# A change to a kernel

A Trainium2 kernel in Tile. Each change is traced through the code before it is run; then its result is given, and at the end why.

## The inputs

From the reference program:

~~~python
D_MODEL = 1024
BATCH = 1
SEQ = 512
DEPTH = 2
D_MIX = D_MODEL
D_SGU = D_MIX // 2
SGU_GROUPS = 4
SGU_GROUP_DIM = D_SGU // SGU_GROUPS
CHUNK = 128
D_ATTN = D_MIX - D_SGU
N_HEADS = 4
HEAD_DIM = D_ATTN // N_HEADS // 2
V_HEAD_DIM = 2 * HEAD_DIM
ROT_DIM = HEAD_DIM // 4
ROPE_THETA = 500000.0
Q_BLOCK = 128
D_FF = 2816
CONV_WIDTH = 3
EPS = 1e-6
D_IN = 2 * D_SGU + 3 * D_ATTN
_first_inputs = first_inputs
_narrow_inputs = first_inputs
DEPTH_2 = 1
D_RNN = D_MODEL // 2
RNN_BLOCKS = 8
RNN_BLOCK = D_RNN // RNN_BLOCKS
CONV_WIDTH_2 = 4
LRU_C = 8.0
N_HEADS_2 = 8
HEAD_DIM_2 = 64
N_KV = 2
REP = N_HEADS_2 // N_KV
D_ATT = N_HEADS_2 * HEAD_DIM_2
CMP_LEN = 32
CMP_STRIDE = 16
CMP_HIDDEN = 256
SLC_BLOCK = 64
SLC_TOPK = 16
WINDOW = 512
Q_BLOCK_2 = 64
D_FF_2 = 4 * D_MODEL
NEG = -1e30
FORCED = 1e4
_drawn_inputs = setup_inputs
def setup_inputs(seed=0):
    out = dict(first_inputs(seed))
    for name, value in second_inputs(seed + 1).items():
        if name != "x":
            out[name + "_2"] = value
    return out
def setup_inputs(seed=0):
    import zlib
    import numpy as np
    out = dict(_drawn_inputs(seed))
    spreads = {}
    factors = {'ada_b_2': 4.934,
     'conv_b_2': 7.848,
     'lru_ba_2': 64.0,
     'lru_bx_2': 24.291,
     'cmp_pos_k_2': 8.0,
     'cmp_pos_v_2': 3.628,
     'norm_rnn_out_2': 4.921,
     'norm_att_out_2': 4.714,
     'post_norm_mix_2': 3.405,
     'pre_norm_mlp_2': 3.27,
     'post_norm_mlp_2': 3.619}
    for name, (base, spread) in spreads.items():
        noise = np.random.default_rng([zlib.crc32(name.encode()), seed]).standard_normal(out[name].shape)
        drawn = base * np.exp(spread * noise) if base else spread * noise
        out[name] = __import__('jax').numpy.asarray(drawn.astype(out[name].dtype))
    for name, factor in factors.items():
        out[name] = (out[name] * factor).astype(out[name].dtype)
    return out
~~~

## The kernel

This version passes the check below. Parts that the changes do not touch are left out, as marked.

~~~python
import concourse.bass as bass
import concourse.tile as tile
from concourse import mybir
import numpy as np
F32 = mybir.dt.float32
F32R = mybir.dt.float32r
I32 = mybir.dt.int32
AF = mybir.ActivationFunctionType
ALU = mybir.AluOpType
AX = mybir.AxisListType
PSUM = bass.MemoryType.PSUM
P = 128
S = 512
D = 1024
KD = D // P
NT = S // P
EPS = 1e-6
BIG = 1e30
DEPTH = 2
FF = 2816
NFF = FF // P
GROUPS = ((0, 8), (8, 16), (16, 22))
# ... lines 23 to 25 left out
NCMP = 31
SCALE = 0.125
LAM_INIT = [0.8 - 0.6 * float(np.exp(-0.3 * l)) for l in range(DEPTH)]
SLOPES = [float(np.float32(2.0 ** (-(h + 1)))) for h in range(HEADS2)]
OFFS = (0, 512, 896, 1152)
TRI = 1280
def _fm(w):
    k, m = w.shape
    return w.reshape(k // P, P, m // P, P).transpose(2, 1, 0, 3).reshape(m // P, P, (k // P) * P)
def _tm(w, step):
    k, n = w.shape
    return w.reshape(k // P // step, step, P, n).transpose(0, 2, 1, 3).reshape(k // P // step, P, step * n)
def _cols(v):
    return np.asarray(v).reshape(-1, P).T
def _layout(i):
# ... lines 41 to 45 left out
    for l in range(DEPTH):
# ... lines 47 to 65 left out
        vec[f"cb{l}"] = _cols(g["conv_b"][l])
    vec["final_norm"] = _cols(g["final_norm"])
    vec["c"] = _cols(g["c_2"][0])
    vec["ada_b"] = _cols(g["ada_b_2"][0])
# ... lines 70 to 85 left out
    vec["sign"] = sign
    at, n0 = {}, 0
    for n, v in vec.items():
        at[n] = n0
        n0 += v.shape[1]
    out["vec"] = np.concatenate(list(vec.values()), axis=1)
    out["ada"] = g["ada_w_2"][0].reshape(2, 512, 48, P).transpose(2, 0, 3, 1)
    w = g["w_in_2"][0]
    out["w_gr"] = _fm(w[:, 0:512])
    out["w_xr"] = _fm(w[:, 512:1024])
    out["w_q2"] = _fm(w[:, 1024:1536])
    out["w_kc"] = _fm(w[:, 1536:1664])
    out["w_vc"] = _fm(w[:, 1664:1792])
    out["w_ks"] = _fm(w[:, 1792:1920])
    out["w_kw"] = _fm(w[:, 2048:2176])
    out["w_vv"] = _tm(np.concatenate([w[:, 1920:2048], w[:, 2176:2304], w[:, 2304:2328]], axis=1), 2)
    z = np.zeros((4, P, 2, P), np.float32)
    for c, n in enumerate("ax"):
        b = g[f"lru_w{n}_2"][0]
        for t in range(4):
            z[t, 0:64, c, 0:64] = b[2 * t]
            z[t, 64:128, c, 64:128] = b[2 * t + 1]
    out["lru"] = z.reshape(4, P, 256)
    for n in "kv":
        out[f"c1_{n}"] = g[f"cmp_w1_{n}_2"][0].reshape(4, 4, P, 256).transpose(0, 2, 1, 3).reshape(4, P, 1024)
        w2 = g[f"cmp_w2_{n}_2"][0].reshape(2, P, 64).transpose(1, 0, 2)
        out[f"c2_{n}"] = np.concatenate([w2, w2], axis=2).reshape(P, 256)
    w = g["w_out_2"][0]
    out["w_o2r"] = _fm(w[0:512]).reshape(4, 2, P, 512).transpose(0, 2, 1, 3).reshape(4, P, 1024)
    out["w_o2a"] = _fm(w[512:1024]).reshape(4, 2, P, 512).transpose(0, 2, 1, 3).reshape(4, P, 1024)
    out["w_f1"] = _fm(g["w_ff1_2"][0])
    out["w_f2"] = _fm(g["w_ff2_2"][0])
    return {n: np.ascontiguousarray(v) for n, v in out.items()}, at
STEPS = ("k1 a0 a1 v0 k2 k3 a2 a3 b03 b34 v1 n0 u0 u1 u2 u3 s0 s1 s2 s3 y0 y1 y2 y3 y4 y5 y6 "
         "y7")
H1, H2 = 6, 6
DENSE = ("b0 q1 b1 w0 h0 w1 c0 p0 h1 c1 x0 t0 q2 x1 q3 l0 l1 x2 p1 x3 t1 l2 g0 o0 l3 g1 o1 g2 o2 g3 o3 f0 n0 "
         "r0 r1 r2 r3")
PIECES = (13, 13, 13, 12) + (7,) * 10 + (9, 3)
ONE_BANKS = (3, 2, 2, 1)
ONE = dict(X=16, V=8, QK=12, p=8, pt=8, rp=4, OT=4, vt=4, u=4)
def program(tc, a, at, out):
    nc = tc.nc
    count = [0]
    def nm(s):
        count[0] += 1
        return f"{s}_{count[0]}"
    import contextlib
    with contextlib.ExitStack() as ctx:
        const = ctx.enter_context(tc.tile_pool(name="const", bufs=1))
        wp = ctx.enter_context(tc.tile_pool(name="weights", bufs=3))
        scope = {}
        def enter(stack, name, banks, **bufs):
            scope["pool"] = stack.enter_context(tc.tile_pool(name=name, bufs=1, reuse_waits="tile"))
            scope["bufs"] = bufs
            scope["ps"] = stack.enter_context(tc.tile_pool(name="ps_" + name, bufs=1, space=PSUM, reuse_waits="tile"))
            scope["banks"] = dict(zip(("mm", "sc", "tr", "o"), banks))
        def tl(shape, dt, tag, bufs=None):
            return scope["pool"].tile(shape, dt, tag=tag, name=nm(tag), bufs=bufs or scope["bufs"][tag])
        def bank(tag="mm"):
            return scope["ps"].tile([P, 512], F32, tag=tag, name=nm(tag), bufs=scope["banks"][tag])
        def t2(tag, dt=F32R):
            return tl([P, 512], dt, tag)
        def wide(tag, n=512):
            return tl([P, 528], F32, tag)[:, :n]
        def small(n, tag, bufs):
            return tl([P, 16], F32, tag, bufs)[:, :n]
        def sqt():
            return wp.tile([P, 512], F32, tag="sq", name=nm("sq"), bufs=2)
        def ctile(shape, name, dt=F32):
            return const.tile(shape, dt, name=name, tag=name)
        V, A, G = nc.vector, nc.scalar, nc.gpsimd
        class Tensor:
            pinned = False
            def matmul(self, *args, **kw):
                self.keep(nc.tensor.matmul(*args, **kw))
            def transpose(self, *args, **kw):
                self.keep(nc.tensor.transpose(*args, **kw))
            def keep(self, i):
                if self.pinned:
                    tc.keep_in_program_order(i)
        T = Tensor()
        latest = [None]
        act = [None]
        def tt(e, o, i0, i1, op):
            i = e.tensor_tensor(o, i0, i1, op=op)
            if e is V:
                latest[0] = i
        def stt(o, i0, s, i1, op0, op1, **kw):
            latest[0] = V.scalar_tensor_tensor(o, i0, s, i1, op0, op1, **kw)
        def here():
            return tc.issue_after(latest[0].ins)
        def gscale(o, i, s, plus=0.0):
            G.tensor_scalar(o, i, s, plus, op0=ALU.mult, op1=ALU.add)
        def fr(ap):
            return ap.bitcast(F32)
# ... lines 182 to 186 left out
        nc.sync.dma_start(vec[:, KD:], a["vec"][:, KD:])
        def col(n, j=0, w=1):
            return vec[:, at[n] + j:at[n] + j + w]
        ident = ctile([P, P], "ident")
        ones = ctile([P, P], "ones")
        G.memset(ones, 1.0)
        G.affine_select(out=ident, in_=ones, pattern=[[1, P]], base=0, channel_multiplier=-1,
                        compare_op=ALU.is_equal, fill=0.0)
        eps = ctile([P, 2], "eps")
# ... lines 196 to 199 left out
        AHEAD = 260
        HALVES = slice(0, 256), slice(256, 512)
        dram = ctx.enter_context(tc.tile_pool(name="parts", bufs=1, space=bass.MemoryType.DRAM))
        PARKED = ([("w_ks", 0), ("w_q2", 0), ("w_kw", 0), ("w_kc", 0), ("w_vc", 0)] +
# ... lines 204 to 206 left out
        def park_steps():
            for n, i in PARKED:
                d = parts[n, i] = dram.tile([2, P, 1024], F32, name=nm("parts"), tag=f"{n}{i}")
                for z in range(2):
                    c = slice(512 * z, 512 * z + 512)
                    lo, hi = t2("pt"), t2("pt")
                    nc.sync.dma_start(fr(lo), a[n][i][:, c])
                    with tc.issue_after(act[0].ins):
                        A.copy(hi, fr(lo))
                    tt(G, lo, fr(lo), fr(hi), ALU.subtract)
                    nc.sync.dma_start(d[0][:, c], fr(hi))
# ... lines 218 to 220 left out
        def prep(src, n=1024):
            if isinstance(src, tuple):
                d = parts.pop(src)
                with tc.high_priority(offset=AHEAD):
                    hi = wp.tile([P, 1024], F32R, tag="whi", name=nm("whi"), bufs=3)
                    nc.sync.dma_start(fr(hi), d[0])
                    lo = wp.tile([P, 1024], F32R, tag="wlo", name=nm("wlo"), bufs=3)
                    nc.sync.dma_start(fr(lo), d[1])
                return hi, lo
            with tc.high_priority(offset=AHEAD):
                raw = wp.tile([P, 1024], F32, tag="raw", name=nm("raw"), bufs=3)
                nc.sync.dma_start(raw[:, :n], src)
                hi = wp.tile([P, 1024], F32R, tag="whi", name=nm("whi"), bufs=3)
                gscale(hi[:, :n], raw[:, :n], 1.0)
                lo = wp.tile([P, 1024], F32R, tag="wlo", name=nm("wlo"), bufs=3)
                tt(V, lo[:, :n], raw[:, :n], fr(hi[:, :n]), ALU.subtract)
            return hi, lo
        def mm3(o, sh, sl, mh, ml, first, last):
            T.matmul(o, sh, mh, start=first, stop=False)
            T.matmul(o, sh, ml, start=False, stop=False)
            T.matmul(o, sl, mh, start=False, stop=last)
        def fm_k(o, w, X, kk, k, nk):
            c = slice(kk * P, kk * P + P)
            mm3(o, w[0][:, c], w[1][:, c], X[k][0], X[k][1], k == 0, k == nk - 1)
        def fm_group(srcs, X, tags):
            ws = [prep(s) for s in srcs]
            os = [bank(t) for t in tags]
            for k in range(KD):
                for o, w in zip(os, ws):
                    fm_k(o, w, X, k, k, KD)
            return os
        def fm(src, X, tag="mm"):
            return fm_group([src], X, [tag])[0]
        def split_scaled(src, gcol, tag):
            hi, lo = t2(tag), t2(tag)
            A.activation(hi, src, AF.Copy, scale=gcol)
            stt(lo, src, gcol, fr(hi), ALU.mult, ALU.subtract)
            return hi, lo
        def split(src, tag):
            hi, lo = t2(tag), t2(tag)
            A.copy(hi, src)
            tt(V, lo, src, fr(hi), ALU.subtract)
            return hi, lo
        class Sums:
            def __init__(self, total, temp=sqt, acc=None, fast=1):
                self.temp, self.fast = temp, total - fast
                self.acc = acc() if acc else wp.tile([P, 512], F32, tag="acc", name=nm("acc"), bufs=2)
                self.n = 0
            def add(self, write, ts=slice(0, 512)):
                self.n += ts.start == 0
                if self.n == 1:
                    write(self.acc)
                    return
                t = self.temp()[:, ts]
                write(t)
                tt(V if self.n > self.fast else G, self.acc[:, ts], self.acc[:, ts], t, ALU.add)
            def square(self, src, scale=1.0, ts=slice(0, 512)):
                self.add(lambda t: A.activation(t, src, AF.Square, scale=scale), ts)
        def columns(o, groups, tiles=range(NT)):
            todo = [(q.acc, c + n, t) for q, c in groups for n, t in enumerate(tiles)]
            for i, (p, c, t) in enumerate(todo):
                T.matmul(o[:, c:c + 1], p[:, t * P:t * P + P], ones[:, 0:1], start=i == 0, stop=i == len(todo) - 1)
        def rstd_col(o, src, n):
            A.activation(o, src, AF.Sqrt, bias=eps, scale=1.0 / n)
            V.reciprocal(o, o)
        def rstd_newton(o, src, n, tag):
            w = src.shape[-1]
            x, t, y = (small(w, tag, 6) for _ in range(3))
            V.tensor_scalar(x, src, 1.0 / n, EPS, op0=ALU.mult, op1=ALU.add)
            V.tensor_scalar(y.bitcast(I32), x.bitcast(I32), -0.5, 1597463007.0, op0=ALU.mult, op1=ALU.add)
            c = 1.0
            for _ in range(3):
                tt(V, t, y, y, ALU.mult)
                tt(V, t, t, x, ALU.mult)
                stt(y, t, 3.0 / (c * c), y, ALU.subtract, ALU.mult)
                c = -0.5 * c * c * c
            V.tensor_scalar(o, y, c, None, op0=ALU.mult)
        def spread(c, tag, o=None):
            n = c.shape[-1]
            o = bank(tag)[:, 0:n * P] if o is None else o
            for t in range(n):
                T.transpose(o[:, t * P:t * P + P], c[:, t:t + 1].to_broadcast([P, P]), ident)
            return o
        def norm_row(sums, tag):
            o = bank(tag)
            columns(o, [(sums, 0)])
            c = small(NT, "rc", 3)
            rstd_col(c, o[:, 0:NT], D)
            return c, spread(c, tag)
        def row():
            return tl([P, 512], F32, "R", 2)
# ... lines 312 to 314 left out
        def ada_steps():
            for j in range(48):
                for z in range(2):
                    raw = t2("vt", F32)
                    nc.sync.dma_start(raw, a["ada"][j, z])
                    stt(raw, raw, 1.0, silu_row[z], ALU.mult, ALU.mult, accum_out=ms[:, 48 * z + j:48 * z + j + 1])
                yield
            tt(V, mod, ms[:, 0:48], ms[:, 48:96], ALU.add)
            tt(V, mod, mod, col("ada_b", 0, 48), ALU.add)
        ada_it = ada_steps()
        def ada():
            with here():
                next(ada_it)
        stack = contextlib.ExitStack()
# ... lines 329 to 355 left out
        def rows(tag="p"):
            x, y, z = (t2(tag, F32) for _ in range(3))
            return [y[:, 384:512], z[:, 0:256], y[:, 0:384], x]
        def stacked(dst, top, bottom):
            nc.sync.dma_start(fr(dst[0:64]), fr(top))
            nc.sync.dma_start(fr(dst[64:128]), fr(bottom))
        def doubled(hi, lo, tag):
            out = []
            for m in range(2):
                ks = t2(tag), t2(tag)
                for k, w in zip(ks, (hi, lo)):
                    stacked(k, w[64 * m:64 * m + 64], w[64 * m:64 * m + 64])
                out.append(ks)
            return out
        def softmax(qs, ks, bias, p, mn, Z, z0):
            for _ in softmax_steps(qs, ks, bias, p, mn, Z, z0):
                pass
# ... lines 373 to 383 left out
        def transposed(p, j):
            o = bank("tr")
            n = 512 - P * j
            for i in range(j, NT):
                T.transpose(o[:, (i - j) * P:(i - j + 1) * P], p[i][:, j * P:j * P + P], ident)
            hi, lo = t2("pt")[:, :n], t2("pt")[:, :n]
            A.copy(hi, o[:, :n])
            tt(V, lo, o[:, :n], fr(hi), ALU.subtract)
            return hi, lo
# ... lines 393 to 418 left out
        def mixer(l, X, sums, on_h):
            li = LAM_INIT[l]
            CR, SR = tl([P, 512], F32, "CR", 1), tl([P, 512], F32, "SR", 1)
            tables(CR, SR)
            def rope(o):
                raw, sh = wide("rp"), wide("rp")
                A.copy(raw, o)
                V.stream_shuffle(sh, raw, shuf)
                tt(V, raw, o, CR, ALU.mult)
                tt(G, sh, sh, SR, ALU.mult)
                tt(G, raw, raw, sh, ALU.add)
                return raw
            def q_of(o):
                r = rope(o)
                hi, lo = t2("rp"), t2("rp")
                A.activation(hi, r, AF.Copy, scale=-SCALE)
                stt(lo, r, -SCALE, fr(hi), ALU.mult, ALU.subtract)
                qs = [t2("QK"), t2("QK")]
                for m in range(2):
                    stacked(qs[m], *(w[64 * m:64 * m + 64] for w in (hi, lo)))
                return qs
            def k_of(o):
                r = rope(o)
                hi, lo = t2("rp"), t2("rp")
                A.copy(hi, r)
                tt(V, lo, r, fr(hi), ALU.subtract)
                return doubled(hi, lo, "QK")
            def qk(hd):
                return q_of(fm(a[f"w_q{l}"][hd], X)), k_of(fm(a[f"w_k{l}"][hd], X))
            OT, Y = [], [None] * 8
            SL = small(16, "SL", 1)
            def attend(hd, qs, ks):
# ... lines 451 to 473 left out
                OT.append(ot)
            def subln(h0, h1):
                c = SL[:, 4 * h0:4 * h1]
                rstd_newton(c, c, P, "nw")
                for hd in range(h0, h1):
                    tt(V, OT[hd], OT[hd], spread(SL[:, 4 * hd:4 * hd + 4], "o"), ALU.mult)
# ... lines 480 to 482 left out
            R = row()
# ... lines 484 to 496 left out
            VA = []
# ... lines 498 to 524 left out
            VT = []
# ... lines 526 to 553 left out
            U = {}
            def gate_u(g):
                o = fm(a[f"w_u{l}"][g], X)
                U[g] = t2("u", F32)
                tt(V, U[g], o, R, ALU.mult)
                A.activation(U[g], U[g], AF.Gelu_apprx_tanh)
            def sgu(g):
                x = bank()
                d = slice(g * P, g * P + P)
                for c in range(NT):
                    T.matmul(x[:, c * P:c * P + P], VT[c][:, d], ws[:, d], start=True, stop=True)
                y = wide("rp")
                b = bs[:, d].unsqueeze(1).to_broadcast([P, 4, P])
                stt(y.rearrange("p (c q) -> p c q", c=4), x.rearrange("p (c q) -> p c q", c=4), col(f"sgu_norm{l}", g),
                    b, ALU.mult, ALU.add)
                tt(G, U[g], y, U[g], ALU.mult)
            QK = {0: qks}
            def do(step):
                c, z = step[0], int(step[1])
                if c == "a":
                    attend(z, *QK.pop(z))
# ... lines 575 to 581 left out
                elif c == "b":
                    subln(z, int(step[2]))
                elif c == "n":
                    gate_norm()
# ... lines 586 to 589 left out
                elif c == "y":
                    Y[z] = split(U[z], "QK") if z < 4 else split_scaled(OT[z - 4], sub, "V")
            for step in STEPS.split():
                do(step)
            for m0, m1, tag in ((0, 3, "mm"), (3, 5, "sc"), (5, 6, "mm"), (6, 7, "mm"), (7, 8, "mm")):
                for m, o in zip(range(m0, m1), fm_group([a[f"w_o{l}"][m] for m in range(m0, m1)], Y, [tag] * (m1 - m0))):
                    tt(V, h[:, m, :], o, h[:, m, :], ALU.add)
                    on_h(m)
        HID = ["V"] * 4 + ["QK"] * 5 + ["OT"] * 2 + ["u"] * 2
        def ffn(l, X, sums, on_h):
            R = row()
            hid = {}
            def conv(o, j):
                t = wide("p", 514)
                G.memset(t[:, 0:2], 0.0)
                tt(V, t[:, 2:514], o, R, ALU.mult)
                y = wide("p")
                A.activation(y, t[:, 0:512], AF.Identity, bias=col(f"cb{l}", j), scale=col(f"cw{l}0", j))
                stt(y, t[:, 1:513], col(f"cw{l}1", j), y, ALU.mult, ALU.add)
                stt(y, t[:, 2:514], col(f"cw{l}2", j), y, ALU.mult, ALU.add)
                return y
            def finish(j, og, ov):
                g = conv(og, j)
                act[0] = A.activation(g, g, AF.Silu)
                v = conv(ov, NFF + j)
                tt(G, g, g, v, ALU.mult)
                hid[j] = split(g, HID[j % len(HID)])
            def up(j, then=None):
                os = fm_group([a[f"w_{n}{l}"][j] for n in "gv"], X, [("mm", "sc", "tr")[j % 3]] * 2)
                if then:
                    then()
                finish(j, *os)
            def down(g0, g1, last):
                n = g1 - g0
                steps = [(m, slice(0, 512)) for m in range(KD)]
                if last and l == DEPTH - 1:
                    steps[H1:] = [(m, ts) for ts in HALVES for m in range(H1, KD)]
                wd = {}
                for i, (m, ts) in enumerate(steps):
                    if ts.start == 0:
                        wd[m] = prep(a[f"w_d{l}"][m][:, g0 * P:g1 * P], n * P)
                    w = wd[m]
                    o = bank(("mm", "sc", "tr")[i % 3])
                    for k in range(n):
                        c = slice(k * P, k * P + P)
                        mm3(o[:, ts], w[0][:, c], w[1][:, c], hid[g0 + k][0][:, ts], hid[g0 + k][1][:, ts],
                            k == 0, k == n - 1)
                    tt(V, h[:, m, ts], o[:, ts], h[:, m, ts], ALU.add)
                    if not last:
                        ada()
                    if last:
                        on_h(m, ts) if l == DEPTH - 1 else on_h(m)
            def stats():
                _, Rp = norm_row(sums, "o")
                A.copy(R, Rp)
            silu_row[:] = wide("rp"), wide("rp")
            for z in range(2):
                A.copy(silu_row[z], spread(silu_c[:, 4 * z:4 * z + 4], "o"))
            for j in range(22):
                up(j, None if j else stats)
                if 2 <= j < 10:
                    ada()
                for _ in range((2 + (j in (13, 16, 19))) * (j > 9)):
                    next(park_it, None)
                if j == 9:
                    down(*GROUPS[0], False)
                if j == 17:
                    down(*GROUPS[1], False)
            if l == DEPTH - 1:
                next(ada_it, None)
            down(*GROUPS[2], True)
        class Next:
            def __init__(self, gain):
                self.gain, self.X, self.sums = gain, {}, Sums(KD)
            def __call__(self, m):
                self.X[m] = split_scaled(h[:, m, :], col(self.gain, m), "X")
                self.sums.square(h[:, m, :])
        nx = Next("attn_norm0")
        for m in range(KD):
            if m > 0:
                nc.sync.dma_start(h[:, m, :], a["x"][:, m, :])
            nx(m)
        fin = [None, None]
        def last(m, ts=slice(0, 512)):
            if m == 0:
                fin[0], fin[1] = (Sums(KD, fast=2) for _ in range(2))
            fin[0].square(h[:, m, ts], ts=ts)
            fin[1].square(h[:, m, ts], col("final_norm", m), ts=ts)
        for l in range(DEPTH):
            n2 = Next(f"ffn_norm{l}")
            mixer(l, nx.X, nx.sums, n2)
            nx = Next(f"attn_norm{l + 1}") if l + 1 < DEPTH else None
            ffn(l, n2.X, n2.sums, nx or last)
        stack.close()
        stack = contextlib.ExitStack()
        enter(stack, "two", (2, 2, 2, 2), X=16, K=8, qt=2, VV=4, QS=8, PC=2, ATT=4, RNN=4, XR=4, q4=1, p=6, pt=4, lr=6, bi=1, cp=1, base=1)
        c12 = ctile([P, 24], "c12")
        def modulated(X, ts, T8, gains, shift, temp):
            for k in range(KD):
                t = temp()[:, ts]
                stt(t, h[:, k, ts], gains[:, k:k + 1], T8, ALU.mult, ALU.mult)
                if ts.start == 0:
                    X.append((t2("X"), t2("X")))
                hi, lo = (w[:, ts] for w in X[k])
                A.activation(hi, t, AF.Identity, bias=shift[:, k:k + 1])
                stt(lo, t, shift[:, k:k + 1], fr(hi), ALU.add, ALU.subtract)
        def rstd_half(o, v):
            A.activation(o, v, AF.Sqrt, scale=1.0 / D)
            V.reciprocal(o, o)
        G1 = ctile([P, KD], "G1")
        stt(G1, mod[:, 8:16], 1.0, col("pre_norm_mix", 0, KD), ALU.add, ALU.mult)
        tt(V, G1, G1, col("final_norm", 0, KD), ALU.mult)
        X = []
        for z, ts in enumerate(HALVES):
            o = bank("tr")
            columns(o, [(fin[0], 0), (fin[1], 2)], (2 * z, 2 * z + 1))
            s1, s2 = c12[:, 2 * z:2 * z + 2], c12[:, 4 + 2 * z:6 + 2 * z]
            v, c = c12[:, 8 + 2 * z:10 + 2 * z], c12[:, 12 + 2 * z:14 + 2 * z]
            V.tensor_scalar(v, o[:, 0:2], EPS, EPS * EPS * D, op0=ALU.mult, op1=ALU.add)
            tt(V, v, o[:, 2:4], v, ALU.add)
            rstd_half(c, v)
            V.tensor_copy(s1, o[:, 0:2])
            V.tensor_copy(s2, o[:, 2:4])
            modulated(X, ts, spread(c, "o"), G1, mod[:, 0:8], lambda: t2("qt", F32))
        rstd_col(c12[:, 0:4], c12[:, 0:4], D)
        for _ in range(2):
            tt(V, c12[:, 4:8], c12[:, 4:8], c12[:, 0:4], ALU.mult)
        gp = ctile([P, 3 * KD], "gp")
        stt(gp[:, 0:8], mod[:, 16:24], 1.0, col("post_norm_mix", 0, KD), ALU.add, ALU.mult)
        stt(gp[:, 8:16], mod[:, 40:48], 1.0, col("post_norm_mlp", 0, KD), ALU.add, ALU.mult)
        stt(gp[:, 16:24], mod[:, 32:40], 1.0, col("pre_norm_mlp", 0, KD), ALU.add, ALU.mult)
        base = t2("base", F32)
        G.iota(base, pattern=[[-1, 512]], base=384, channel_multiplier=1, allow_small_or_imprecise_dtypes=True)
        G.affine_select(out=base, in_=base, pattern=[[-1, 512]], base=384, channel_multiplier=1,
                        compare_op=ALU.is_ge, fill=256 * BIG)
        def distances(g):
            b = t2("cp", F32)
            G.iota(b, pattern=[[128, 4], [0, 4], [-16, 32]], base=-31, channel_multiplier=1,
                   allow_small_or_imprecise_dtypes=True)
            bv = b.rearrange("p (i h n) -> p i h n", i=4, h=4)
            for z in range(4):
                gscale(bv[:, :, z, :], bv[:, :, z, :], SLOPES[4 * g + z])
            G.affine_select(out=b, in_=b, pattern=[[128, 4], [0, 4], [-16, 32]], base=-31, channel_multiplier=1,
                            compare_op=ALU.is_ge, fill=BIG)
            return b
        own = ctile([P, 4], "own")
        G.affine_select(out=own, in_=ones[:, 0:4], pattern=[[-32, 4]], base=0, channel_multiplier=1,
                        compare_op=ALU.is_ge, fill=0.0)
        G.affine_select(out=own, in_=own, pattern=[[32, 4]], base=31, channel_multiplier=-1,
                        compare_op=ALU.is_ge, fill=0.0)
        valid = ctile([P, 1], "valid")
        G.affine_select(out=valid, in_=ones[:, 0:1], pattern=[[0, 1]], base=-31, channel_multiplier=1,
                        compare_op=ALU.is_ge, fill=0.0)
        def fm_steps(src):
            w = prep(src)
            o = bank()
            for k in range(KD):
                if k:
                    yield
                fm_k(o, w, X, k, k, KD)
            return o
        def blocks(n):
            o = yield from fm_steps((f"w_{n}c", 0))
            ke = wide("lr", 528).rearrange("p (g t) -> p g t", g=2)
            G.memset(ke[:, :, 256:264], 0.0)
            for g in range(2):
                for r in range(2):
                    A.copy(ke[64 * r:64 * r + 64, g, 0:256], o[64 * g:64 * g + 64, r::2])
            out = []
            for z in range(2):
                af = wide("lr").rearrange("p (e c) -> p e c", c=64)
                for g in range(2):
                    tt(V, af[:, :, 32 * g:32 * g + 32], ke[:, g, 8 * z:8 * z + 256].rearrange("p (n e) -> p e n", e=8),
                       col(f"pos_{n}", 8 * z, 8).unsqueeze(2).to_broadcast([P, 8, 32]), ALU.add)
                ah, al = (tl([P, 8, 66], F32R, "lr") for _ in range(2))
                G.memset(fr(ah[:, :, 64:66]), 0.0)
                G.memset(fr(al[:, :, 64:66]), 0.0)
                A.copy(ah[:, :, 0:64], af)
                tt(V, al[:, :, 0:64], af, fr(ah[:, :, 0:64]), ALU.subtract)
                out.append((ah, al))
            CK["kv".index(n)] = out
            yield
        def gelu(x, t):
            A.activation(t, x, AF.Square)
            V.tensor_scalar(t, t, 0.044715, 1.0, op0=ALU.mult, op1=ALU.add)
            tt(V, t, t, x, ALU.mult)
            A.activation(t, t, AF.Tanh, scale=float(np.sqrt(2.0 / np.pi)))
            V.tensor_scalar(t, t, 0.5, 0.5, op0=ALU.mult, op1=ALU.add)
            tt(V, x, x, t, ALU.mult)
        HV = {}
        def compress(n):
            xs = CK["kv".index(n)]
            o = bank()
            for c in range(4):
                w = prep(a[f"c1_{n}"][c])
                for q in range(4):
                    e = 4 * c + q
                    m = slice(256 * q, 256 * q + 256)
                    ah, al = xs[e // 8]
                    mm3(o[0:66, 0:256], ah[:, e % 8, :], al[:, e % 8, :], w[0][:, m], w[1][:, m], e == 0, e == 15)
                    if e % 2 and e < 15:
                        yield
            w3 = wide("lr")
            hid, g = w3[0:64, 0:256], w3[0:64, 256:512]
            A.copy(hid, o[0:64, 0:256])
            gelu(hid, g)
            HV[n] = hid
            yield
        def turned_hidden(n):
            hid = HV[n]
            o = bank("tr")
            for z in range(2):
                T.transpose(o[:, 64 * z:64 + 64 * z], hid[:, z * P:z * P + P], ident[0:64, 0:64])
            hh, hl = (wide("lr").bitcast(F32R) for _ in range(2))
            if n == "k":
                hh, hl, ov = hh[:, 0:128], hl[:, 0:128], o[:, 0:128]
                A.copy(hh, ov)
                tt(V, hl, ov, fr(hh), ALU.subtract)
            else:
                ov = o[:, 0:128].rearrange("p (c n) -> p c n", n=32).unsqueeze(2).to_broadcast([P, 4, 4, 32])
                hv, lv = (q.rearrange("p (c r n) -> p c r n", r=4, n=32) for q in (hh, hl))
                A.copy(hv, ov)
                tt(V, lv, ov, fr(hv), ALU.subtract)
            HV[n] = hh, hl, prep(a[f"c2_{n}"], 256)
            yield
        def compressed_kv(n):
            hh, hl, w = HV[n]
            o = bank("tr")
            if n == "k":
                for z in range(2):
                    m, c = slice(64 * z, 64 * z + 64), slice(z * P, z * P + P)
                    mm3(o[:, 0:64], w[0][:, c], w[1][:, c], hh[:, m], hl[:, m], z == 0, z == 1)
                kc = tl([P, 128], F32R, "kc", 1)
                kv = kc.rearrange("p (g e n) -> p g e n", g=2, e=2)
                ov = o[:, 0:64].rearrange("p (g n) -> p g n", g=2)
                A.copy(kv[:, :, 0, :], ov)
                tt(V, kv[:, :, 1, :], ov, fr(kv[:, :, 0, :]), ALU.subtract)
                CK[0] = kc
                yield
                return
            CK[1] = []
            for g in range(2):
                ov = o[:, 64 * g:64 + 64 * g]
                for z in range(2):
                    m, c = slice((2 * z + g) * P, (2 * z + g) * P + P), slice(z * P, z * P + 64)
                    mm3(ov, hh[:, m], hl[:, m], w[0][:, c], w[1][:, c], z == 0, z == 1)
                v = tl([P, 128], F32R, "vc", 2)
                A.copy(v[:, 0:64], ov)
                tt(V, v[:, 64:128], ov, fr(v[:, 0:64]), ALU.subtract)
                vz = tl([P, 4, 128], F32R, "vz", 2)
                tt(G, vz, fr(v).unsqueeze(1).to_broadcast([P, 4, 128]), own.unsqueeze(2).to_broadcast([P, 4, 128]), ALU.mult)
                CK[1].append(vz)
            yield
        first = {}
        def project_first(names):
            ws = [prep(src) for src in names.values()]
            os = [bank(t) for t in ("mm", "mm", "sc")]
            for ts in HALVES:
                for k in range(KD):
                    for o, w in zip(os, ws):
                        c = slice(k * P, k * P + P)
                        mm3(o[:, ts], w[0][:, c], w[1][:, c], X[k][0][:, ts], X[k][1][:, ts], k == 0, k == KD - 1)
            first.update(zip(names, os))
        def keys(src):
            o = first.pop(src)
            hi, lo = t2("qt"), t2("qt")
            A.copy(hi, o)
            tt(V, lo, o, fr(hi), ALU.subtract)
            return doubled(hi, lo, "K")
        QS = {}
        def queries(m):
            o = first.pop(m) if m in first else (yield from fm_steps(("w_q2", m)))
            hi, lo = t2("qt"), t2("qt")
            A.activation(hi, o, AF.Copy, scale=-SCALE)
            stt(lo, o, -SCALE, fr(hi), ALU.mult, ALU.subtract)
            for z in range(2):
                q = t2("QS")
                stacked(q, hi[64 * z:64 * z + 64], lo[64 * z:64 * z + 64])
                QS[2 * m + z] = q
            yield
        PC, TURNED = {}, []
        def compressed(g):
            KC = CK[0]
# ... lines 873 to 896 left out
            tt(G, pv, pv, Z.unsqueeze(2).to_broadcast([P, 16, 32]), ALU.mult)
            PC[g] = p
            yield
        def turned(g):
            p = PC[g]
            o = bank()
            for i in range(NT):
                T.transpose(o[:, i * P:i * P + P], p[:, i * P:i * P + P], ident)
            PC[g] = split(o, "PC")
            TURNED.append(g)
            yield
        ATT = [None] * 4
        asum = Sums(4)
        OUT = {}
        def bias_of(hd):
            b = t2("bi", F32)
            gscale(b, base, SLOPES[hd])
            return b
        PR, DONE = {}, []
        def scores(hd, b):
            g = hd // 4
            mn, Z = (small(4, "sa", 8) for _ in range(2))
            p = rows()
            if b == 0:
                BI[hd] = bias_of(hd)
            n = 0
            for _ in softmax_steps(QS[hd], KS[b][g], BI[hd], p, mn, Z, 0):
                n += 1
                if n < 4:
                    yield
            V.reciprocal(Z, Z)
            tt(V, Z, Z, gates[:, :, 8 + 8 * b + hd], ALU.mult)
            for i in (3, 2, 1, 0):
                gscale(p[i], p[i], Z[:, i:i + 1])
            PR[hd, b] = p
            yield
        def values(hd, b):
            g = hd // 4
            p = PR.pop((hd, b))
            d = slice((2 * b + g) * P, (2 * b + g) * P + P)
            todo = []
            def product():
                j, (ph, pl) = todo.pop(0)
                if b + j == 0:
                    OUT[hd] = bank("o")
                n = slice(P * j, 512)
                T.matmul(OUT[hd][:, n], VV[j][:, d], ph, start=b + j == 0, stop=False)
                T.matmul(OUT[hd][:, n], VV[j][:, d], pl, start=False, stop=False)
            for j in range(NT):
                todo.append((j, transposed(p, j)))
                yield
                if j:
                    product()
                    yield
            product()
            if b:
                DONE.append(hd)
            yield
        def combine(hd):
            g, z = hd // 4, hd % 4
            o = OUT.pop(hd)
            T.matmul(o, CK[1][g][:, z, :], PC[g][0], start=False, stop=False)
            T.matmul(o, CK[1][g][:, z, :], PC[g][1], start=False, stop=True)
            if hd % 2 == 0:
                ATT[hd // 2] = t2("ATT", F32)
            t = ATT[hd // 2][64 * (hd % 2):64 * (hd % 2) + 64]
            A.copy(t, o[64:128])
            tt(V, t, o[0:64], t, ALU.add)
            if hd % 2 == 1:
                asum.square(ATT[hd // 2])
        RNN, XR = {}, {}
        rsum = Sums(4)
        LR = {}
        def gate_rnn(m):
            o = yield from fm_steps(("w_gr", m))
            x = RNN[m] = t2("RNN", F32)
            A.copy(x, o)
            t = wide("lr")
            A.activation(t, x, AF.Square)
            gscale(t, t, 0.044715, 1.0)
            tt(G, t, t, x, ALU.mult)
            A.activation(t, t, AF.Tanh, scale=float(np.sqrt(2.0 / np.pi)))
            stt(x, t, 1.0, x, ALU.add, ALU.mult)
            yield
        def lru_in(m):
            o = yield from fm_steps(("w_xr", m))
            t = wide("lr", 516)
            G.memset(t[:, 0:3], 0.0)
            A.copy(t[:, 3:515], o)
            y = t2("XR", F32)
            A.activation(y, t[:, 0:512], AF.Identity, bias=col("conv_b", m), scale=col("conv_w0", m))
            for j in range(1, 4):
                stt(y, t[:, j:j + 512], col(f"conv_w{j}", m), y, ALU.mult, ALU.add)
            XR[m] = y
            yield
        def lru_gates(m):
            y = XR[m]
            xh, xl = (wide("lr").bitcast(F32R) for _ in range(2))
            A.copy(xh, y)
            tt(V, xl, y, fr(xh), ALU.subtract)
            w = prep(a["lru"][m], 256)
            gt = []
            for z in range(2):
                o = bank()
                c = slice(z * P, z * P + P)
                mm3(o, w[0][:, c], w[1][:, c], xh, xl, True, True)
                gt.append(wide("lr"))
                A.activation(gt[z], o, AF.Tanh, bias=hb[:, 4 * z + m:4 * z + m + 1], scale=0.5)
            if m % 2 == 0:
                LR["q"] = tl([P, 2, 512], F32, "q4")
            aa, q = t2("qt", F32), LR["q"][:, m % 2, :]
            A.activation(aa, gt[0], AF.Exp, bias=nsp4[:, m:m + 1], scale=nsp4[:, m:m + 1])
            A.activation(q, gt[0], AF.Tanh, bias=sp4[:, m:m + 1], scale=sp4[:, m:m + 1])
            A.activation(gt[0], aa, AF.Square)
            stt(q, gt[0], 1.0, q, ALU.add, ALU.mult)
            stt(y, gt[1], 1.0, y, ALU.add, ALU.mult)
            LR[m] = aa
            if m % 2:
                q = LR["q"]
                A.activation(q, q, AF.Sqrt, scale=0.0625)
                for i in (m - 1, m):
                    z = XR[i]
                    tt(G, z, z, q[:, i % 2, :], ALU.mult)
                    V.tensor_tensor_scan(z, LR[i], z, 0.0, ALU.mult, ALU.add)
            yield
        def lru_out(m):
            tt(G, RNN[m], XR[m], RNN[m], ALU.mult)
            rsum.square(RNN[m])
        Y = [None] * 8
        def half_norm(sums, tiles, gain, k0):
            o = bank("tr")
            columns(o, [(sums, 0)])
            c = small(4, "rc", 3)
            rstd_newton(c, o[:, 0:4], 512, "nw")
            yield
            R = spread(c, "tr")
            for m in range(4):
                tt(V, tiles[m], tiles[m], R, ALU.mult)
                Y[k0 + m] = split_scaled(tiles[m], col(gain, m), "X")
            yield
        def normed():
            R1 = wide("lr")
            A.copy(R1, spread(c12[:, 0:4], "tr"))
            for k in range(KD):
                stt(h[:, k, :], h[:, k, :], col("final_norm", k), R1, ALU.mult, ALU.mult)
            yield
        Z, WR, EARLY = [], {}, []
        def out_part(o, w, k0, m, ts=slice(0, 512), first=True, last=True):
            for k in range(4):
                c = slice((m % 2) * 512 + k * P, (m % 2) * 512 + k * P + P)
                mm3(o[:, ts], w[0][:, c], w[1][:, c], *(q[:, ts] for q in Y[k0 + k]), first and k == 0, last and k == 3)
        def rnn_out(m):
            if m % 2 == 0:
                WR[m // 2] = prep(("w_o2r", m // 2))
            o = bank()
            for k in range(4):
                if k:
                    yield
                c = slice((m % 2) * 512 + k * P, (m % 2) * 512 + k * P + P)
                mm3(o, WR[m // 2][0][:, c], WR[m // 2][1][:, c], *Y[k], k == 0, k == 3)
            Z.append(t2("QS", F32))
            EARLY.append(m)
            A.copy(Z[m], o)
            yield
        project_first({"w_ks": ("w_ks", 0), 0: ("w_q2", 0), "w_kw": ("w_kw", 0)})
        KS = [keys("w_ks")]
        for _ in queries(0):
            pass
        KS.append(keys("w_kw"))
        gates = ctile([P, NT, 24], "gates")
        VV = []
        os = [bank(t) for t in ("mm", "o", "mm", "o")]
        for c in range(4):
            w = prep(a["w_vv"][c], 560)
            for kk in range(2):
                k = 2 * c + kk
                n = slice(280 * kk, 280 * kk + 280)
                for t in range(NT):
                    tok = slice(t * P, t * P + P)
                    mm3(os[t][:, 0:280], X[k][0][:, tok], X[k][1][:, tok], w[0][:, n], w[1][:, n], k == 0, k == KD - 1)
        for t in range(NT):
            v = t2("VV")
            vv = v.rearrange("p (c e) -> p c e", c=4)
            ov = os[t][:, 0:256].rearrange("p (c e) -> p c e", c=4)
            A.copy(vv[:, :, 0:64], ov)
            tt(V, vv[:, :, 64:128], ov, fr(vv[:, :, 0:64]), ALU.subtract)
            A.activation(gates[:, t, :], os[t][:, 256:280], AF.Tanh, scale=0.5)
            VV.append(v)
        V.tensor_scalar(gates, gates, 0.5, 0.5, op0=ALU.mult, op1=ALU.add)
        BI, CK = {}, {}
        step = {"b": lambda z: blocks("kv"[z]), "w": lambda z: compress("kv"[z]), "h": lambda z: turned_hidden("kv"[z]),
                "c": lambda z: compressed_kv("kv"[z]), "p": compressed, "t": turned, "q": queries, "g": gate_rnn,
                "x": lru_in, "l": lru_gates, "r": rnn_out, "f": lambda z: normed(),
                "n": lambda z: half_norm(rsum, RNN, "norm_rnn_out", 0)}
        def pieces(names):
            for n in names.split():
                if n[0] == "o":
                    lru_out(int(n[1]))
                    continue
                yield from step[n[0]](int(n[1]))
        T.pinned = True
        dense = pieces(DENSE)
        units = [(hd, b) for hd in range(8) for b in range(2)]
        for _ in scores(*units[0]):
            next(dense)
        for u, n in enumerate(PIECES):
            ahead = scores(*units[u + 1]) if u + 1 < len(units) else iter(())
            steps = [ahead] * 4 + [values(*units[u])] * 8
            done = 0
            for i, it in enumerate(steps):
                next(it, None)
                while DONE and DONE[0] // 4 in TURNED:
                    combine(DONE.pop(0))
                while done * len(steps) < n * (i + 1):
                    next(dense, None)
                    done += 1
        half = half_norm(asum, ATT, "norm_att_out", 4)
        for n, it in ((5, half), (6, half), (99, None)):
            for _ in range(n):
                next(dense, None)
            if it:
                next(it)
        T.pinned = False
        sums = [Sums(KD, fast=n, temp=lambda: t2("pt", F32), acc=lambda q=q: t2(q, F32))
                for q, n in (("cp", 2), ("bi", 2), ("base", KD))]
        def y_out(o, m, ts):
            g, z = gp[:, m:m + 1], Z[m][:, ts]
            if m in EARLY:
                y = z
                tt(V, y, o[:, ts], y, ALU.add)
            else:
                y = o[:, ts]
            sums[0].square(y, ts=ts)
            sums[1].square(y, g, ts=ts)
            sums[2].add(lambda t: stt(t, y, g, h[:, m, ts], ALU.mult, ALU.mult), ts)
            A.activation(z, y, AF.Copy, scale=g)
        full = slice(0, 512)
        ws = {}
        for i, (m, ts) in enumerate([(m, full) for m in range(H2)] + [(m, ts) for ts in HALVES for m in range(H2, KD)]):
            if m == len(Z):
                Z.append(t2("QS", F32))
            o = bank(("mm", "sc")[i % 2])
            for n in range(m in EARLY, 2):
                if m % 2 == 0 and ts.start == 0:
                    ws[n] = prep(("w_o2" + "ra"[n], m // 2))
                out_part(o, ws[n], 4 * n, m, ts, n == 0 or m in EARLY, n == 1)
            y_out(o, m, ts)
        Rs = []
        cy = tl([P, 16], F32, "cy", 1)
        for z, ts in enumerate(HALVES):
            o = bank("tr")
            columns(o, list(zip(sums, (0, 2, 4))), (2 * z, 2 * z + 1))
            q = 8 * z
            r, u, v, c = (cy[:, q + 2 * i:q + 2 * i + 2] for i in range(4))
            rstd_col(r, o[:, 0:2], D)
            tt(V, u, o[:, 2:4], r, ALU.mult)
            stt(u, o[:, 4:6], 2.0, u, ALU.mult, ALU.add)
            tt(V, u, u, r, ALU.mult)
            tt(V, v, u, c12[:, 4 + 2 * z:6 + 2 * z], ALU.add)
            rstd_col(c, v, D)
            b = bank("o")
            spread(r, None, o=b[:, 0:256])
            spread(c, None, o=b[:, 256:512])
            Rs.append(b)
        X = []
        for z, ts in enumerate(HALVES):
            T3 = {}
            for k in list(range(KD)) + [KD, KD + 1]:
                if k < KD:
                    if z == 0:
                        X.append((t2("X"), t2("X")))
                    T3[k] = t2("pt", F32)[:, ts]
                    tt(V, T3[k], Z[k][:, ts], Rs[z][:, 0:256], ALU.mult)
                    tt(G, h[:, k, ts], h[:, k, ts], T3[k], ALU.add)
                k -= 2
                if k < 0:
                    continue
                t = t2("qt", F32)[:, ts]
                stt(t, h[:, k, ts], gp[:, 16 + k:17 + k], Rs[z][:, 256:512], ALU.mult, ALU.mult)
                hi, lo = (w[:, ts] for w in X[k])
                A.activation(hi, t, AF.Identity, bias=mod[:, 24 + k:25 + k])
                stt(lo, t, mod[:, 24 + k:25 + k], fr(hi), ALU.add, ALU.subtract)
        hid = {}
        HID2 = ["K"] * 3 + ["VV"] * 2 + ["qt", "PC"] + ["XR"] * 2 + ["RNN"] * 2 + ["ATT"] * 2 + ["p"] * 3
        def relu2(j, o):
            r = wide("lr")
            A.activation(r, o, AF.Relu)
            q = wide("lr")
            tt(G, q, r, r, ALU.mult)
            hid[j] = split(q, HID2[j % len(HID2)])
        def ff1(j):
            relu2(j, fm(a["w_f1"][j], X, ("mm", "sc", "tr", "o")[j % 4]))
        y2 = [t2("QS", F32) for _ in range(KD)]
        fsum = Sums(KD, fast=2, temp=lambda: t2("pt", F32))
        def final_rstd(z):
            o = bank("sc")
            columns(o, [(fsum, 0)], (2 * z, 2 * z + 1))
            rstd_col(cy[:, 8 * z:8 * z + 2], o[:, 0:2], D)
        def ff2(g0, g1):
            steps = [(m, full) for m in range(KD)]
            if g1 == 32:
                steps[6:] = [(m, ts) for ts in HALVES for m in (6, 7)]
            ws, os = {}, {}
            for m, ts in steps:
                if ts.start == 0:
                    ws[m] = prep(a["w_f2"][m][:, g0 * P:g1 * P])
                    os[m] = bank(("mm", "sc", "tr", "o")[m % 4])
                w, o = ws[m], os[m]
                tail = g1 == 32 and m == 7 and ts.start
                if tail:
                    final_rstd(0)
                for k in range(8):
                    c = slice(k * P, k * P + P)
                    mm3(o[:, ts], w[0][:, c], w[1][:, c], hid[g0 + k][0][:, ts], hid[g0 + k][1][:, ts], k == 0, k == 7)
                if g0 == 0:
                    A.copy(y2[m], o)
                else:
                    tt(V, y2[m][:, ts], o[:, ts], y2[m][:, ts], ALU.add)
                if g1 == 32:
                    fsum.square(y2[m][:, ts], ts=ts)
                    A.activation(y2[m][:, ts], y2[m][:, ts], AF.Copy, scale=gp[:, 8 + m:9 + m])
# ... lines 1218 to 1222 left out
        for g in range(4):
            ff2(8 * g, 8 * g + 8)
            for j in range(8 * g + 10, min(8 * g + 18, 32)):
                ff1(j)
        Rs = [spread(cy[:, 0:2], "mm")]
        final_rstd(1)
        Rs.append(spread(cy[:, 8:10], "o"))
        for R, ts in zip(Rs, HALVES):
            for m in range(KD):
                t = y2[m][:, ts]
                tt(V, t, t, R, ALU.mult)
                tt(V if m % 3 == 1 else G, h[:, m, ts], h[:, m, ts], t, ALU.add)
                if m % 2:
                    nc.sync.dma_start(out[:, m - 1:m + 1, ts], h[:, m - 1:m + 1, ts])
        stack.close()
def kernel(**inputs):
    import concourse.bacc as _bacc
    from concourse.bass_utils import run_bass_kernel_spmd as _run
    arrays, at = _layout(inputs)
    nc = _bacc.Bacc("TRN2", target_bir_lowering=False, num_devices=1, dynamic_dma_scratch_size=1024)
    a, ins = {}, {}
    for n, v in arrays.items():
        ins[f"in_{n}_dram"] = v
        a[n] = nc.dram_tensor(f"in_{n}_dram", v.shape, mybir.dt.from_np(v.dtype), kind="ExternalInput").ap()
    out = nc.dram_tensor("out_0_dram", (P, KD, S), F32, kind="ExternalOutput").ap()
# ... lines 1248 to 1253 left out
~~~

## The check

Each version is built for the chip and then run in the instruction-level simulator with its race detector on. The run must end, and the outputs must be finite and agree with the reference within bounds. A version can fail by a data race, a semaphore race, a deadlock, NaN or inf, wrong values, a read of memory that it has not written, or a refusal by the build. The simulator fills memory that was never written with NaN and refuses most reads of bytes that still belong to an earlier tile. Tile gives a tile its slot at its first write; tiles of one tag take their slots in the order in which the code first writes them, while other ready work may be reordered; a deadlock over slots is found when the kernel is built. The race detector takes semaphore waits and drains, with what follows from them, as order. Queue order serves between TensorE's matmuls and transposes, except in the row-tile case below; on another engine it does not order a compute instruction's write after an earlier compute instruction's read, whatever the distance. It also counts as data races, when nothing orders them, two engines on one PSUM bank and 32-partition quadrant, reads included; two matmuls from different row tiles of one tiling mode into one bank and quadrant; and two Pool instructions in which different Q7 cores both read or both write the same 16 partitions, the cores being counted from each operand's start partition. A wait on an engine's compute instruction covers its earlier compute instructions. Most reads of SBUF or PSUM bytes last written under another tensor's name are refused, padding included.

## Change 1, to the kernel above

~~~diff
--- before.py
+++ after.py
@@ -119,9 +119,9 @@
 STEPS = ("k1 a0 a1 v0 k2 k3 a2 a3 b03 b34 v1 n0 u0 u1 u2 u3 s0 s1 s2 s3 y0 y1 y2 y3 y4 y5 y6 "
          "y7")
 H1, H2 = 6, 6
-DENSE = ("b0 q1 b1 w0 h0 w1 c0 p0 h1 c1 x0 t0 q2 x1 q3 l0 l1 x2 p1 x3 t1 l2 g0 o0 l3 g1 o1 g2 o2 g3 o3 f0 n0 "
-         "r0 r1 r2 r3")
-PIECES = (13, 13, 13, 12) + (7,) * 10 + (9, 3)
+DENSE = ("b0 q1 w0 b1 h0 q2*4 c0 q2 w1 p0 x0 h1 x1*3 c1 t0 x1 f0 q3 l0 f1 x2 f2 l1 p1 x3 f3 l2 t1 f4 g0 o0 f5 l3 "
+         "g1 o1 f6 g2 o2 f7 g3 o3 n0 r0 r1 r2 r3 r4 r5")
+PIECES = (16, 16, 16, 15) + (8,) * 8 + (7, 1, 5, 6)
 ONE_BANKS = (3, 2, 2, 1)
 ONE = dict(X=16, V=8, QK=12, p=8, pt=8, rp=4, OT=4, vt=4, u=4)
 def program(tc, a, at, out):
@@ -682,7 +682,7 @@
             ffn(l, n2.X, n2.sums, nx or last)
         stack.close()
         stack = contextlib.ExitStack()
-        enter(stack, "two", (2, 2, 2, 2), X=16, K=8, qt=2, VV=4, QS=8, PC=2, ATT=4, RNN=4, XR=4, q4=1, p=6, pt=4, lr=6, bi=1, cp=1, base=1)
+        enter(stack, "two", (2, 2, 2, 2), X=16, K=8, qt=2, VV=4, QS=8, PC=2, ATT=4, RNN=4, XR=4, q4=1, p=6, pt=4, aa=2, lr=6, bi=1, cp=1, base=1)
         c12 = ctile([P, 24], "c12")
         def modulated(X, ts, T8, gains, shift, temp):
             for k in range(KD):
@@ -1004,7 +1004,7 @@
                 A.activation(gt[z], o, AF.Tanh, bias=hb[:, 4 * z + m:4 * z + m + 1], scale=0.5)
             if m % 2 == 0:
                 LR["q"] = tl([P, 2, 512], F32, "q4")
-            aa, q = t2("qt", F32), LR["q"][:, m % 2, :]
+            aa, q = t2("aa", F32), LR["q"][:, m % 2, :]
             A.activation(aa, gt[0], AF.Exp, bias=nsp4[:, m:m + 1], scale=nsp4[:, m:m + 1])
             A.activation(q, gt[0], AF.Tanh, bias=sp4[:, m:m + 1], scale=sp4[:, m:m + 1])
             A.activation(gt[0], aa, AF.Square)
@@ -1034,12 +1034,12 @@
                 tt(V, tiles[m], tiles[m], R, ALU.mult)
                 Y[k0 + m] = split_scaled(tiles[m], col(gain, m), "X")
             yield
-        def normed():
-            R1 = wide("lr")
-            A.copy(R1, spread(c12[:, 0:4], "tr"))
-            for k in range(KD):
-                stt(h[:, k, :], h[:, k, :], col("final_norm", k), R1, ALU.mult, ALU.mult)
-            yield
+        R1 = []
+        def normed(k):
+            if k == 0:
+                R1.append(t2("RNN", F32))
+                A.copy(R1[0], spread(c12[:, 0:4], "tr"))
+            stt(h[:, k, :], h[:, k, :], col("final_norm", k), R1[0], ALU.mult, ALU.mult)
         Z, WR, EARLY = [], {}, []
         def out_part(o, w, k0, m, ts=slice(0, 512), first=True, last=True):
             for k in range(4):
@@ -1086,32 +1086,39 @@
         BI, CK = {}, {}
         step = {"b": lambda z: blocks("kv"[z]), "w": lambda z: compress("kv"[z]), "h": lambda z: turned_hidden("kv"[z]),
                 "c": lambda z: compressed_kv("kv"[z]), "p": compressed, "t": turned, "q": queries, "g": gate_rnn,
-                "x": lru_in, "l": lru_gates, "r": rnn_out, "f": lambda z: normed(),
+                "x": lru_in, "l": lru_gates, "r": rnn_out,
                 "n": lambda z: half_norm(rsum, RNN, "norm_rnn_out", 0)}
         def pieces(names):
+            live = {}
             for n in names.split():
-                if n[0] == "o":
-                    lru_out(int(n[1]))
+                n, _, m = n.partition("*")
+                if n[0] in "of":
+                    (lru_out if n[0] == "o" else normed)(int(n[1]))
                     continue
-                yield from step[n[0]](int(n[1]))
+                it = live.setdefault(n, step[n[0]](int(n[1])))
+                for _ in range(int(m or 99)):
+                    if next(it, 1):
+                        break
+                    yield
         T.pinned = True
         dense = pieces(DENSE)
-        units = [(hd, b) for hd in range(8) for b in range(2)]
+        units = [(0, 0), (1, 0), (0, 1), (1, 1)] + [(hd, b) for hd in range(2, 8) for b in range(2)]
         for _ in scores(*units[0]):
             next(dense)
         for u, n in enumerate(PIECES):
             ahead = scores(*units[u + 1]) if u + 1 < len(units) else iter(())
             steps = [ahead] * 4 + [values(*units[u])] * 8
-            done = 0
-            for i, it in enumerate(steps):
+            done, at_w = 0, 0
+            for it, w in zip(steps, (2, 1, 1, 1, 1, 2, 1, 2, 1, 2, 2, 2)):
                 next(it, None)
                 while DONE and DONE[0] // 4 in TURNED:
                     combine(DONE.pop(0))
-                while done * len(steps) < n * (i + 1):
+                at_w += w
+                while done * 18 < n * at_w:
                     next(dense, None)
                     done += 1
         half = half_norm(asum, ATT, "norm_att_out", 4)
-        for n, it in ((5, half), (6, half), (99, None)):
+        for n, it in ((6, half), (6, half), (99, None)):
             for _ in range(n):
                 next(dense, None)
             if it:
~~~

### Trace

1. The diff, hunk by hunk.
 - `DENSE`/`PIECES`: new order, split names (`q2*4`, `x1*3`), `f0`..`f7`, new `r4 r5`. Counts are (16,16,16,15), eight 8s, then (7,1,5,6).
 - `enter("two", ...)`: new tag `aa=2`; `bi=1` and `p=6` stay.
 - `lru_gates`: `aa` moves from tag `qt` to tag `aa`.
 - `normed(k)`: one slice of `h` per call; R1 now comes from tag `RNN` (4 slots), via a `tr` bank.
 - `pieces`: resumable generators kept in `live`; `o` and `f` take no yield.
 - `units`: now (0,0),(1,0),(0,1),(1,1), then heads 2..7 with both branches each.
 - Pacing weights (2,1,1,1,1,2,1,2,1,2,2,2), sum 18; tail counts become 6, 6, 99.

2. `pieces`. `live.setdefault(n, step[...](...))` builds a fresh generator on the second `q2`, but its body never starts, and the stored one is resumed. A yielded None is falsy, so the loop yields on; exhaustion returns 1 and breaks. `q2*4` runs k=0..3 and the later `q2` runs k=4..7. The accumulation therefore has `start` at k=0 and `stop` at k=7, once each.

3. Does the half-open `q2` or `x1` bank starve `mm` (2 banks)? Between the parts of `q2` stands `c0`, on `tr`. Between the parts of `x1` stand `c1` (`tr`) and `t0` (`bank()`, the second `mm` bank). `split(o, "PC")` inside `t0` empties that bank before `x1` resumes. At most two are open, and each group has its own bank, so no `start` clears another's bits.

4. Tag `lr`, 6 slots, in the new order. `w0` leaves `w3` live. `b1` adds ke, af, ah, al (5 live), then the second af (6 at most, or 5 once the first af is read), and ah and al take the slots of ke and the first af. At the end w3, ah, al, ah, al are live, 5 in all. `h0`: hh takes the free slot, and hl takes that of `w3`, whose last readers are the transposes issued before it. `c0` releases both. After `w1` the four of `b1` go. The printed users fit; any use in `compressed` is left out.

5. Tag `RNN`, 4 slots: R1, RNN[0], RNN[1], RNN[2], then RNN[3] needs the slot of R1. The string reads `... g2 o2 f7 g3 o3`, so the last reader of R1, in `f7`, precedes the write in `g3`. R1 is written by `A.copy(R1[0], spread(...))` at `f0`, ahead of every read. Each h slice is scaled once, k=0..7.

6. Tag `aa`: `l0` and `l1` take two, and the scans at m=1 read both; `l2` and `l3` follow. Two slots suffice. The pool grows by 2 x 2048 = 4096 bytes a partition; the total cannot be formed from the printed parts.

7. `r4 r5`: `rnn_out(4)` calls `prep(("w_o2r", 2))`, which pops the entry. In the tail m=4 is in `EARLY`, so `range(1, 2)` skips n=0 and nothing pops it twice. m=6 still prepares `("w_o2r", 3)`. Z[4] and Z[5] need QS slots of early heads; these pieces come after about 148 dense steps, at the end of the units, when heads 0..5 have been scored.

8. Order of queries against scores: `q1` ends after 16 dense steps, and `scores(2,0)` runs in u=3, after 4+48=52. `q2` ends near 42, and `scores(4,0)` runs in u=7, after 91. No key is missing.

9. `o` banks: OUT[0] opens in u=0 and OUT[1] in u=1, which fills both. Head 0 enters DONE at the end of u=2. OUT[2] opens in u=4, after at least 67 dense steps, while `t0` ends at 64 plus the yields of `p0` (left out). With a few yields `combine(0)` and `combine(1)` come first in program order; the exact count cannot be read.

10. The `units` order against `BI`. `scores` holds:
 `if b == 0: BI[hd] = bias_of(hd)`, and `bias_of` holds `b = t2("bi", F32)`, with `bi=1`: one slot.
 Trips of `scores`:
 - (0,0): BI[0] is written into the only slot.
 - (1,0), in u=0: BI[1] asks for a slot through `gscale(b, base, SLOPES[1])`.
 - (0,1), in u=1: `softmax_steps(..., BI[0], ...)` reads BI[0] again.
 - (1,1), in u=2: reads BI[1].
 Before the change (0,0),(0,1) came together, so every read of BI[0] was issued ahead of the write of BI[1].

11. Can BI[1] get its slot? BI[0] is released only after all its accessors, and `scores(0,1)` is one. That use is later in the program, so the question is whether `scores(0,1)` can be scheduled ahead of the write of BI[1]. Other ready work may be reordered, hence each resource is checked.
 - Tag `p`, 6 slots, three per `rows()`: unit 0 takes three and unit 1 the other three. Tiles of one tag are first written in code order, so the p tiles of (0,1) follow those of (1,0). The body of `softmax_steps` is left out, but `bias` is handed to it with `p`, and the probabilities of (1,0) cannot be complete without BI[1].
 - Slots of `p` for (0,1) come from `values(0,0)`, but first writes still queue behind those of (1,0).
 - PE: `T.pinned = True`, so the matmuls of (1,0) precede those of (0,1). The score results of (1,0) sit in PSUM until the softmax, which needs the bias, drains them. There are only two `sc` banks for four row blocks, if the scores use `sc`.
 - Also pinned: `values(1,0)` transposes p of unit 1, which needs BI[1], and much of the later PE work stands behind it.

12. The cycle: write of BI[1] waits for release of BI[0]; release waits for the softmax of (0,1); that softmax waits for first writes and PE work standing behind (1,0); (1,0) waits for BI[1]. One link on unseen lines is the point inside `softmax_steps` at which the bias is read. Were it late, but no later than the instruction that drains the score banks, the banks and pinned order still hold (0,1) back.

13. For heads 2..7 the branches are adjacent again, so one `bi` slot would serve there. The fault sits only in the first four units.

14. Ranking. The slot cycle over `bi` depends on no timing and is met when the kernel is scheduled at build, before any simulated access. The generators, `RNN`, `aa`, `lr` and `w_o2r` close. The forecast is a deadlock over the single `bi` slot, found at build.

Verdict before the run: it deadlocks (chance of passing: 5 in 100).

### Result

The version deadlocked.

~~~text
DeadlockException: Deadlock detected!
Tile bi_2023_10433 (needed by I-10434, InstTensorScalarPtr from kernel.py::179) is waiting for a slot of tag 'bi' of pool 'two' (bufs=1); all of that tag's slots are held by bi_2010_10383.
Tile cp_2305_11592 (needed by I-11593, InstIota from kernel.py::727) is waiting for a slot of tag 'cp' of pool 'two' (bufs=1); all of that tag's slots are held by cp_2151_10989.
Tile whi_2060_10594 (needed by I-10595, InstTensorScalarPtr from kernel.py::179) is waiting for a slot of tag 'whi' of pool 'weights' (bufs=3); all of that tag's slots are held by whi_2012_10390, whi_2035_10497, whi_2057_10574.
Tile raw_2104_10782 (needed by I-10783, InstDMACopy from kernel.py::232) is waiting for a slot of tag 'raw' of pool 'weights' (bufs=3); all of that tag's slots are held by raw_2059_10592, raw_2068_10622, raw_2072_10645.
Tile sc_2026_10454 (needed by I-10455, InstMatmult from kernel.py::161) is waiting for a slot of tag 'sc' of pool 'ps_two' (bufs=2); all of that tag's slots are held by sc_2024_10435, sc_2025_10446.
If the tiles on a line above must be live at the same time, raise bufs= for their tag or give some of them another tag.
  line 1255, in kernel: with tile.TileContext(nc, schedule_with_timeline_sim=True) as tc:
~~~

## Trying a fix

Steps 10 to 12 found it: `bi_2023_10433` is BI[1], and holder `bi_2010_10383` is BI[0], kept for `scores(0,1)`. The repair tried here supplies a second bias tile. Tag `ATT` has four slots, the fourth idle until head 6's `combine`, so BI[1] fits there without new bytes.

~~~diff
--- before.py
+++ after.py
@@ -910,5 +910,5 @@
         OUT = {}
         def bias_of(hd):
-            b = t2("bi", F32)
+            b = t2("ATT" if hd == 1 else "bi", F32)
             gscale(b, base, SLOPES[hd])
             return b
~~~

BI[0] and BI[1] then live in different tags. BI[2] follows `scores(0,1)`, so `bi` closes; ATT[3] needs BI[1]'s slot only after `scores(1,1)`. No bytes are added here, but `aa` already grew the pool by 4096 per partition. The `o` banks are a second risk: `t0` ends at dense step 64 plus the yields of `p0`, and `combine(0)` has until step 70. Both look likely to hold. Chance of passing: 80 in 100.

The patched version passed the check.

The pass confirms the cause, and that the `aa` space and the `o` banks hold here; the patched version was not run on a chip. The patch cures the fault and keeps the new `units`. It gives up one spare `ATT` slot until `scores(1,1)` has read it. The test `hd == 1` serves a pair of interleaved heads only if one of them is head 1: interleaving two other heads would need it changed. No other printed place needs mending.

## Why change 1 failed

A slot passes to a new tile only when all accessors of the old tile are done, and that follows from the stated slot behaviour and the message. Before the change both branches of a head were adjacent in `units`, so each bias had its last reader in the code before the next bias was written. Heads 2 to 7 still have that order.

On a chip. The build stops while the instructions are being ordered, so no program exists and nothing reaches a chip.

The trace in hindsight. Steps 10 to 12 decided it. The recounts hold: `q1` ends at 16 dense steps, `q2` at 42, `scores(2,0)` starts after 52 and `scores(4,0)` after 91; `t0` ends at 64 plus the yields of `p0`, and OUT[2] opens after at least 67. The growth of 4096 bytes for `aa` is right.

Step 11 guessed at left-out lines of `softmax_steps`: "if the scores use `sc`". The `sc` line of the message supports that guess. Step 12 also rested on the unseen point at which the bias is read. Steps 4, 7 and 9 rested partly on the left-out `compressed`. The counts 52, 91 and 67 in steps 8 and 9, and the limit of step 70 in the fix, take four yields from the first `scores`; that needs at least three yields in `softmax_steps`, whose lines are left out. The failing run left the `RNN`, `aa` and `lr` slots and the `o` banks open; the patched version keeps those lines, adds no bytes and passes, so they close in it.

To carry over. When a change interleaves units that share a value created by one and reused by a later one, count the values live between first write and last reader against `bufs` of their tag. Then check whether anything keeps that last reader behind the blocked write, such as pinned matmuls, full PSUM banks or the order of first writes in another tag.
